# A change to a kernel

A Trainium2 kernel in raw Bass. Each change is traced through the code before it is run; then its result is given, and at the end why.

## The inputs

From the reference program:

~~~python
D_MODEL = 1024
BATCH = 1
SEQ = 256
DEPTH = 2
HYENA_WIDTH = D_MODEL // 2
HYENA_ORDER = 2
SHORT_CONV = 3
FILTER_EMB = 33
FILTER_HIDDEN = 64
HYENA_TARGET = 1e-2
FAST_DECAY_PCT = 0.3
SLOW_DECAY_PCT = 1.5
N_DIFF_HEADS = 4
DIFF_HEAD_DIM = 64
DIFF_V_DIM = 2 * DIFF_HEAD_DIM
QK_WIDTH = N_DIFF_HEADS * 2 * DIFF_HEAD_DIM
ATTN_WIDTH = N_DIFF_HEADS * DIFF_V_DIM
ROPE_THETA = 10000.0
Q_BLOCK = 128
N_BRANCHES = 2
IN_WIDTH = 3 * HYENA_WIDTH + 2 * QK_WIDTH + ATTN_WIDTH + N_BRANCHES * D_MODEL
D_FF = 2752
N_EXPERTS = 8
TOP_K = 2
MOE_BLOCK = 128
N_DENSE = (DEPTH + 1) // 2
N_MOE = DEPTH // 2
RMS_EPS = 1e-6
kernel_name = "hybrid_hyena_diffattn_moe_encoder"
F32 = jnp.float32
~~~

## The kernel

This version passes the check below. Parts that the changes do not touch are left out, as marked.

~~~python
from contextlib import ExitStack
import numpy as np
import concourse.bass as bass
from concourse import mybir
ALU = mybir.AluOpType
ACT = mybir.ActivationFunctionType
AX_X = mybir.AxisListType.X
F32 = mybir.dt.float32
F32R = mybir.dt.float32r
I32 = mybir.dt.int32
P = 128
D = 1024
# ... lines 13 to 24 left out
CHUNK = 256
NCH = FF // CHUNK
TAIL = FF - NCH * CHUNK
MIX_SLABS = 28
FFN_SLABS = 36
# ... lines 30 to 37 left out
FIRST = {("mix", 0): 0, ("ffn", 0): MIX_SLABS, ("mix", 1): MIX_SLABS + FFN_SLABS,
         ("ffn", 1): 2 * MIX_SLABS + FFN_SLABS}
STAGES = [("mix", 0), ("ffn", 0), ("mix", 1), ("ffn", 1)]
LENGTH = {"mix": MIX_SLABS, "ffn": FFN_SLABS}
# ... lines 42 to 46 left out
PLACE = {("mix", 0): 0, ("ffn", 0): MIX_SLABS, ("mix", 1): MIX_SLABS + FFN_PLACES, ("ffn", 1): 2 * MIX_SLABS + FFN_PLACES}
def raw_place(stage, p):
    return PLACE[stage] + (p if stage[0] == "mix" else ffn_place(p))
# ... lines 50 to 53 left out
def width_of(stage, p):
    return FFN_WIDTHS[p % FFN_SLABS] if stage[0] == "ffn" else SLAB
FFN_WIDTHS = [4 * CHUNK] * 4 + [SLAB] * 27 + [8 * TAIL] * 2 + [SLAB, D, D // 2]
SLAB_AT = [P * sum(FFN_WIDTHS[:p]) for p in range(FFN_SLABS)] + [3 * FF * D]
def raw_value(stage, p):
    return 16 * (raw_place(stage, p) // RAW_SLOTS + 1)
def block_place(layer, b, p, late=False):
    if p >= FFN_SLABS:
        b, p = b + 1, p - FFN_SLABS
        return PLACE["ffn", layer] + (FFN_PLACES * b if b < NE else FFN_PLACES * (NE - 1) + FFN_SLABS) + ffn_place(p)
    return PLACE["ffn", layer] + FFN_PLACES * b + ffn_place(p, late)
def back(p, late=False):
    place = ffn_place(p, late)
    if place < RAW_SLOTS:
        return p + RAW_SLOTS - place
    place -= 2 * RAW_SLOTS if late and p in REJOINED else RAW_SLOTS
    return p - (2 * place + 1 if place < 2 else place if late and place >= LATE_SLAB else place + 2)
CHUNKS = ["v", "x1", "q", "x2", "k", "av", "g0", "g1", "g2", "g3"]
COLUMN = {"x1": 0, "x2": 512, "v": 1024, "q": 1536, "k": 2048, "av": 2560,
          "g0": 3072, "g1": 3584, "g2": 4096, "g3": 4608}
PLAN = [("hf0", [0, 1, 2, 3]), ("ht", [4, 5, 6, 7]), ("ft0", [0, 1, 2, 3]),
        ("v", [4, 5, 6, 7]), ("hf1", [0, 1, 2, 3]), ("x1", [4, 5, 6, 7]), ("ft1", [0, 1, 2, 3]),
# ... lines 76 to 86 stand in the diff
    steps = [("f1", [0]), ("f2", [1])] if layer == 0 else []
    for step in PLAN:
        if layer + 1 < DEPTH and step[0] in NEXT_HIDDEN:
            steps.append(NEXT_HIDDEN[step[0]])
        steps.append(step)
    return steps + (PLAN_MOE if layer == 1 else [])
BANKS = dict(plan(0) + plan(1))
LAST_SLAB = {}
for _i, _c in enumerate(CHUNKS):
    LAST_SLAB[_c] = 2 * _i + 1
LAST_SLAB.update({"ph0": 20, "ph1": 21, "pa0": 22, "pa1": 23, "wo0": 25, "wo1": 27})
def turns(counted):
    count, out = [0] * 8, {}
    for layer in range(DEPTH):
        for step, banks in plan(layer):
            for b in banks:
                count[b] += int(counted(step))
                out[layer, step, b] = count[b]
    return out
FILLS = turns(lambda step: step not in LAST_SLAB)
DRAINS = turns(lambda step: 1)
ROUND = 12582912.0
TWO_PI = (6.28125, 0.0019350051879882812, 3.019916050561733e-07)
PI_BELOW = 3.1415925
Q_FIRST = [0, NCH + 1]
# ... lines 112 to 118 left out
def trunk(nc, x_in, slabs, par_d, lamv_d, wf1_d, wf2_d, bf_d, wf3_d, hyb_d, nffn_d, wr_d,
# ... lines 120 to 134 left out
    def sem(name):
        if name not in semaphores:
            semaphores[name] = ctx.enter_context(nc.semaphore(name))
        return semaphores[name]
# ... lines 139 to 199 left out
    silu_done, act_done = sem("silu_done"), sem("act_done")
# ... lines 201 to 205 left out
    class Steps:
        def __init__(self, eng, name):
            self.eng, self.own, self.count, self.last = eng, sem(name), 0, None
        def do(self, ins, signal=None, value=None):
# ... lines 210 to 213 left out
            self.last = (signal, value)
        def settle(self):
            if self.last is not None:
                self.eng.wait_ge(*self.last)
    def event(name, layer):
        return sem(f"{name}_{layer}")
    def wait_filled(eng, layer, step, i):
        b = BANKS[step][i]
        if step in LAST_SLAB:
            eng.wait_ge(slab_used, FIRST["mix", layer] + LAST_SLAB[step] + 1)
        else:
            eng.wait_ge(filled[b], FILLS[layer, step, b])
    def bank(step, i):
        return PS[BANKS[step][i]]
# ... lines 228 to 233 left out
    def drain_of(layer, step, i):
        b = BANKS[step][i]
        return drained[b], DRAINS[layer, step, b]
    def wait_drained(eng, layer, step, i):
        eng.wait_ge(*drain_of(layer, step, i))
    S_MAX, S_NEG, S_SUM, S_FAC = (STAT[:, 64 + 4 * i:68 + 4 * i] for i in range(4))
    def router(dve, v, tt, ts, stt):
# ... lines 241 to 254 left out
        for tb in range(TB):
            wait_filled(dve, 1, "rt", tb)
            reduce(lg[:, tb, :], bank("rt", tb)[:, 0:2 * NE].rearrange("p (a e) -> p e a", a=2), *drain_of(1, "rt", tb))
        for tb in range(TB):
            wait_drained(dve, 1, "rt", tb)
# ... lines 260 to 284 left out
        wait_filled(dve, 1, "pos", 0)
        counted = bank("pos", 0)[:, 0:TB * NE].rearrange("p (t e) -> p t e", t=TB)
# ... lines 287 to 291 left out
        v.do(vec.tensor_copy(R["counts"][:, :], bank("pos", 0)[:, 0:(TB + 1) * NE]), *drain_of(1, "pos", 0))
    def router_ranks(dve, v, tt, ts, stt):
# ... lines 294 to 300 left out
        wait_drained(dve, 1, "pos", 0)
# ... lines 302 to 434 left out
    def _(sp):
# ... lines 436 to 439 left out
        sp.dma_start(IDENT[:, :], cst_d[:, 0:P]).then_inc(sem("ident_loaded"), 16)
# ... lines 441 to 446 left out
        for layer in range(DEPTH):
            stage, first = ("mix", layer), FIRST["mix", layer]
            for p in range(MIX_SLABS):
                slot = raw_slot(stage, p)
                put(slot, RAW[:, slot, :], slabs["mix"][layer, p], first + p - RAW_SLOTS + 1 if first + p >= RAW_SLOTS else None)
            first = FIRST["ffn", layer]
# ... lines 453 to 516 left out
        sp.wait_ge(sem("stored"), 16 * 4)
    @block.gpsimd
    def _(pool):
        g = Steps(pool, "pool_steps")
        def rstd(layer, name, src, dst, n, width):
            pool.wait_ge(event(f"{name}_ss", layer), 1)
            if width == D:
                g.do(nc.gpsimd.tensor_tensor(dst, src, STAT[:, TB:2 * TB], ALU.add))
                g.settle()
                src = dst
            g.do(nc.gpsimd.tensor_scalar(dst, src, 1.0 / width, EPS, ALU.mult, ALU.add))
            g.settle()
            s = event(f"{name}_rstd", layer)
            g.do(nc.gpsimd.tensor_tensor(dst, dst, HALF[:, 0:n], ALU.pow), s, 1)
        g.do(nc.gpsimd.memset(LO_SUM[0:LCAP, :].bitcast(F32), 0.0), sem("lo_zeroed"), 1)
        g.do(nc.gpsimd.memset(HALF[:, :], -0.5))
        g.settle()
        for layer in range(DEPTH):
            if layer:
                wait_drained(pool, layer - 1, "fht", 3)
                load_parameters(pool, layer)
            rstd(layer, "norm_mix", STAT[:, 0:TB], STAT[:, 4:4 + TB], TB, D)
            rstd(layer, "q", STAT[:, 8:24], STAT[:, 24:40], 16, DH)
# ... lines 540 to 545 stand in the diff
                g.do(nc.gpsimd.tensor_tensor(STAT[:, 80 + 2 * (h % 2):82 + 2 * (h % 2)], STAT[:, 84:86],
                                             HALF[:, 0:TB], ALU.pow), event("o_rstd", layer), h + 1)
            if layer + 1 < DEPTH:
                wait_filled(pool, layer, "yT", 1)
                load_hidden(pool, layer + 1)
            if layer == 1:
                wait_filled(pool, layer, "yaT", 1)
                pool.dma_start(R["g_row"][:, :], nffn_d.to_broadcast([P, D])).then_inc(sem("moe_loaded"), 16)
                pool.dma_start(R["wr"][:, :, :], wr_d.rearrange("(k p) e -> p k e", p=P)).then_inc(sem("moe_loaded"), 16)
                pool.dma_start(R["moec"][:, :], moec_d).then_inc(sem("moe_loaded"), 16)
            rstd(layer, "norm_ffn", STAT[:, 0:TB], STAT[:, 4:4 + TB], TB, D)
            if layer == 0:
                g.do(nc.gpsimd.memset(X_SQUARED[:, 0, :], 0.0), sem("zeros_ready"), 1)
        pool.wait_ge(y_free, 32)
        nc.gpsimd.memset(R["y_lo"][:, :].bitcast(F32), 0.0).then_inc(sem("y_lo_ready"), 2)
        pool.wait_ge(sem("rows_known"), 1)
        for tb in range(TB):
            pool.wait_ge(sem("h_scaled"), tb + 1)
            for k in range(TOPK):
                pool.indirect_dma_start(slot_h, bass.IndirectOffsetOnAxis(R["rowi"][:, k, tb:tb + 1], 0), HG[:, tb, :], None)\
                    .then_inc(sem("slots_filled"), 16)
        pool.wait_ge(y_free, 16 * LIGHT + 32)
# ... lines 568 to 575 left out
    def _(act):
# ... lines 577 to 586 left out
        def split_to(last, stage):
            first = FIRST[stage]
            while done[0] <= min(last, first + LENGTH[stage[0]] - 1):
                n = done[0]
                p = n - first
                split(n, raw_value(stage, p), raw_slot(stage, p), n % SPLIT_SLOTS, width_of(stage, p), raw_half(stage, p))
                done[0] += 1
        for layer in range(DEPTH):
            stage = ("mix", layer)
            first = FIRST[stage]
            def ahead(step):
                split_to(first + LAST_SLAB[step] + 2, stage)
# ... lines 599 to 623 left out
            for step, _ in PLAN:
                if layer + 1 < DEPTH and step in ("wo0", "wo1"):
                    sine(layer + 1, int(step[2]))
                if step in LAST_SLAB:
                    ahead(step)
                elif step == "mTa":
                    ahead("pa1")
                if step == "ht":
                    for i in range(4):
                        wait_filled(act, layer, "ht", i)
                        for j in range(2):
                            kd = 2 * i + j
                            copy(HTH[:, kd, :], bank("ht", i)[:, j * T:(j + 1) * T], event("ht_hi", layer), kd + 1,
                                 scale=PAR[:, PAR_GM + kd:PAR_GM + kd + 1])
                    split_to(first + 2, stage)
# ... lines 639 to 642 left out
                if step in ("v", "x1", "x2"):
                    c = ("v", "x1", "x2").index(step)
# ... lines 645 to 649 left out
                        evac(step, i, UPAD[:, c % 2, i, 1:T + 1].rearrange("p (i t) -> p t i", t=TB),
                             bank(step, i)[:, 0:T].rearrange("p (t i) -> p t i", t=TB))
                elif step in ("q", "k", "av"):
                    if step == "q":
                        act.wait_ge(event("fpm", layer), 4)
                    c = ("q", "k", "av").index(step)
                    for tb in range(TB):
                        evac(step, tb, QKV[:, c, tb, :])
                elif step in ("vT", "x1T", "x2T"):
                    c = ("x1T", "x2T", "vT").index(step)
                    for tb in range(TB):
                        evac(step, tb, XV[:, c, tb, :])
                elif step in ("g0", "g1", "g2", "g3"):
                    c = int(step[1])
                    for tb in range(TB):
                        wait_filled(act, layer, step, tb)
                        a.do(nc.scalar.activation(GATES[:, tb, c // 2, (c % 2) * 512:(c % 2 + 1) * 512],
                                                  bank(step, tb)[:, :], ACT.Sigmoid), *drain_of(layer, step, tb))
                elif step in ("qT", "kT"):
                    act.wait_ge(event("conv_done", layer), 12)
                    dst = QT if step == "qT" else KT
                    for i in range(2):
# ... lines 672 to 677 stand in the diff
                    for c in range(2):
                        for tb in range(TB):
                            k = 2 * c + tb
                            a.do(nc.scalar.activation(R["e"][:, tb, c, :], bank(step, c)[:, tb * T:(tb + 1) * T],
                                                      ACT.Exp, scale=DH ** -0.5, bias=S_NEG[:, k:k + 1],
                                                      accum_out=S_SUM[:, k:k + 1]),
                                 *(drain_of(layer, step, c) if tb else (None, None)))
                elif step[:2] == "aT":
                    evac(step, 0, R["aT"][:, :, :].rearrange("p a b -> p (a b)"))
                elif step in ("av0", "av1", "av2", "av3"):
                    h = int(step[2])
                    wait_filled(act, layer, step, 0)
                    if h >= 2:
                        act.wait_ge(event("o_rstd", layer), h - 1)
                    for tb in range(TB):
                        a.settle()
                        a.do(nc.scalar.activation(SQUARES[:, :], bank(step, 0)[:, tb * DV:(tb + 1) * DV], ACT.Square,
                                                  accum_out=STAT[:, 56 + 2 * (h % 2) + tb:57 + 2 * (h % 2) + tb]),
                             *((event("o_ss", layer), h + 1) if tb == 1 else (None, None)))
                elif step in ("yT", "yaT", "mTa", "mTb", "fht"):
                    if step == "fht":
                        break
                    at = 4 if step in ("yaT", "mTb") else 0
                    for i in range(len(BANKS[step])):
# ... lines 702 to 705 left out
            first = FIRST[stage]
            def turned_h(i):
                wait_filled(act, layer, "fht", i)
                for j in range(2):
                    kd = 2 * i + j
                    copy(HTH[:, kd, :], bank("fht", i)[:, j * T:(j + 1) * T], event("fht_hi", layer), kd + 1,
# ... lines 712 to 720 left out
            split_to(first, stage)
            for half in range(2):
# ... lines 723 to 725 left out
                if half == 0:
                    split_to(first + 1, stage)
                elif layer == 0:
                    split_to(first + 2, stage)
# ... lines 730 to 733 left out
            if layer == 1:
                split_to(first + 2, stage)
# ... lines 736 to 746 left out
            def silu(q, n, parity, width=CHUNK):
                act.wait_ge(slab_used, n + 1)
                if not isinstance(q, int) or q:
                    act.wait_ge(act_done, q)
# ... lines 751 to 784 left out
            def silu_light(q, k, parity, width=CHUNK):
                act.wait_ge(sem("lo_added"), k + 1)
                act.wait_ge(act_done, q)
# ... lines 788 to 792 left out
            def light_block(b, l):
                n0, r0 = FFN_SLABS * b + first, 0
                qb, k0 = (NCH + 1) * b + Q_FIRST[1], (NCH + 1) * l
# ... lines 796 to 828 left out
            def ffn_block(b, is_moe, spread=False, y_added=None):
# ... lines 830 to 832 left out
                qb = (NCH + 1) * b + Q_FIRST[layer] if fixed else act.snap((NCH + 1) * b + Q_FIRST[layer])
# ... lines 834 to 884 left out
            if layer == 0:
                act.wait_ge(event("norm_ffn_rstd", 0), 1)
                ffn_block(0, False)
                done[0] = FIRST["mix", 1]
# ... lines 889 to 899 left out
    def _(dve):
# ... lines 901 to 913 left out
        def split_to(last, stage):
            first = FIRST[stage]
            while done[0] <= min(last, first + LENGTH[stage[0]] - 1):
                n = done[0]
                split(n, raw_slot(stage, n - first), n % SPLIT_SLOTS, width_of(stage, n - first),
                      raw_half(stage, n - first))
                done[0] += 1
        def flat(ap):
            return ap.rearrange("p a b -> p (a b)")
        for layer in range(DEPTH):
            stage = ("mix", layer)
            first = FIRST[stage]
            def sine_arg(which, step, j):
# ... lines 927 to 935 left out
                for part in TWO_PI:
                    v.settle()
                    stt(arg, rnd, -part, arg, ALU.mult, ALU.add)
# ... lines 939 to 956 left out
            if layer == 0:
                dve.wait_ge(sem("ident_loaded"), 16)
            diagonal("norm_mix", "h_ready")
            fb, fpm = R["fb"], R["fpm"]
            def turned_h(i):
                dve.wait_ge(event("fht_hi", layer), 2 * i + 2)
                for j in range(2):
                    kd = 2 * i + j
                    stt(HTL[:, kd, :], bank("fht", i)[:, j * T:(j + 1) * T], PAR[:, PAR_GF + kd:PAR_GF + kd + 1],
                        HTH[:, kd, :].bitcast(F32), ALU.mult, ALU.subtract,
                        *(drain_of(layer, "fht", i) if j else (None, None)))
            def norm_rope(step, c, rstd_at):
# ... lines 969 to 976 left out
                split_to(first + LAST_SLAB[step] + 3, stage)
# ... lines 978 to 983 left out
                for tb in range(TB):
                    y = QKV[:, c, tb, :].rearrange("p (s d) -> p s d", d=DH)
                    x1, x2 = y[:, :, 0:32], y[:, :, 32:64]
                    cos, sin = (ROPE[:, k, tb, :].unsqueeze(1).broadcast_to([P, 8, 32]) for k in range(2))
                    t = TMP[:, tb * 512:(tb + 1) * 512].rearrange("p (k s d) -> p k s d", k=2, d=32)
                    tt(t[:, 0], x2, sin, ALU.mult)
                    tt(t[:, 1], x1, sin, ALU.mult)
                    v.settle()
                    tt(x1, x1, cos, ALU.mult)
                    tt(x2, x2, cos, ALU.mult)
                    v.settle()
                    tt(x1, x1, t[:, 0], ALU.subtract)
                    tt(x2, x2, t[:, 1], ALU.add, event(f"{step}_roped", layer), tb + 1)
# ... lines 997 to 1005 left out
            def multiply_spectra(o, kt):
                re, im = YS[:, kt, 0, :], YS[:, kt, 1, :]
                v.settle()
                tt(t0, FSP[:, kt, o, 1, :], im, ALU.mult)
                tt(t1, FSP[:, kt, o, 1, :], re, ALU.mult)
                v.settle()
                tt(re, FSP[:, kt, o, 0, :], re, ALU.mult)
                tt(im, FSP[:, kt, o, 0, :], im, ALU.mult)
                v.settle()
                tt(re, re, t0, ALU.subtract)
                tt(im, im, t1, ALU.add)
# ... lines 1017 to 1023 left out
            for step, _ in PLAN:
                if layer + 1 < DEPTH and step in ("wo0", "wo1"):
                    sine_arg(layer + 1, f"n{int(step[2]) + 1}", int(step[2]))
                if step in LAST_SLAB and step != "g3":
                    split_to(first + LAST_SLAB[step] + 2, stage)
                elif step == "mTa":
                    split_to(first + LAST_SLAB["pa1"] + 2, stage)
# ... lines 1031 to 1047 left out
                elif step == "ht":
                    for i in range(4):
                        dve.wait_ge(event("ht_hi", layer), 2 * i + 2)
                        for j in range(2):
                            kd = 2 * i + j
                            stt(HTL[:, kd, :], bank("ht", i)[:, j * T:(j + 1) * T], PAR[:, PAR_GM + kd:PAR_GM + kd + 1],
                                HTH[:, kd, :].bitcast(F32), ALU.mult, ALU.subtract,
                                *(drain_of(layer, "ht", i) if j else (None, None)))
                    v.do(vec.memset(UPAD[:, :, :, 0:1], 0.0))
                    v.do(vec.memset(UPAD[:, :, :, T + 1:T + 2], 0.0), event("pads", layer), 1)
                    split_to(first + 2, stage)
# ... lines 1059 to 1061 left out
                elif step in ("v", "x1", "x2"):
                    c = ("v", "x1", "x2").index(step)
# ... lines 1064 to 1087 left out
                elif step in ("cf0", "cf1"):
                    if step == "cf0":
                        wait_filled(dve, layer, "x2T", 1)
                    v.settle()
                    butterflies(step, YS[:, 0, :, :], YS[:, 1, :, :])
                    if step == "cf0":
                        multiply_spectra(0, 0)
                        split_to(first + LAST_SLAB["g0"] + 1, stage)
                        multiply_spectra(0, 1)
                        split_to(first + LAST_SLAB["g0"] + 2, stage)
                        even_odd_spectra(0)
                elif step in ("ci0", "ci1"):
                    o = int(step[2])
                    for tb in range(TB):
                        wait_filled(dve, layer, step, tb)
                        wait_drained(dve, layer, ("x1T", "x2T")[o], tb)
                        tt(XV[:, o, tb, :], XV[:, o, tb, :], bank(step, tb)[:, :], ALU.mult,
                           *drain_of(layer, step, tb))
                elif step[:2] == "sc":
                    h = int(step[2])
                    for c in range(2):
                        wait_filled(dve, layer, step, c)
                        v.do(vec.tensor_reduce(S_MAX[:, 2 * c:2 * c + 2],
# ... lines 1111 to 1120 stand in the diff
                    v.settle()
                    ts(S_FAC[:, 2:4], S_FAC[:, 2:4], LAM[:, 4:5], None, ALU.mult)
                    if h:
                        wait_filled(dve, layer, f"aT{h - 1}", 0)
                    v.settle()
                    for tb in range(TB):
                        ts(R["a"][:, tb, :], R["e"][:, tb, 1, :], S_FAC[:, 2 + tb:3 + tb], None, ALU.mult)
                    v.settle()
                    for tb in range(TB):
                        stt(R["a"][:, tb, :], R["e"][:, tb, 0, :], S_FAC[:, tb:tb + 1], R["a"][:, tb, :],
                            ALU.mult, ALU.add, event("a_ready", layer), 2 * h + tb + 1)
                elif step[:2] == "av" and step != "av":
                    h = int(step[2])
                    wait_filled(dve, layer, step, 0)
                    dve.wait_ge(event("o_rstd", layer), h + 1)
                    for tb in range(TB):
                        stt(QKV[:, 2, tb, h * DV:(h + 1) * DV], bank(step, 0)[:, tb * DV:(tb + 1) * DV],
                            STAT[:, 80 + 2 * (h % 2) + tb:81 + 2 * (h % 2) + tb], PAR[:, PAR_SUB:PAR_SUB + DV],
                            ALU.mult, ALU.mult, *(drain_of(layer, step, 0) if tb else (None, None)))
                elif step in ("yT", "yaT", "mTa", "mTb"):
                    at = 4 if step in ("yaT", "mTb") else 0
                    for i in range(len(BANKS[step])):
                        dve.wait_ge(event(f"{step}_hi", layer), i + 1)
# ... lines 1144 to 1151 stand in the diff
                    for tb in range(TB):
                        wait_filled(dve, layer, step, tb)
                        wait_drained(dve, layer, f"g{step[2]}", tb)
                        tt(GATES[:, tb, 0, half], GATES[:, tb, 0, half], bank(step, tb)[:, :], ALU.mult,
                           *drain_of(layer, step, tb))
                elif step[:2] == "pa":
                    half = slice(int(step[2]) * 512, int(step[2]) * 512 + 512)
                    for tb in range(TB):
                        wait_filled(dve, layer, step, tb)
                        wait_drained(dve, layer, f"g{2 + int(step[2])}", tb)
                        v.settle()
                        tt(TMP[:, 0:512], GATES[:, tb, 1, half], bank(step, tb)[:, :], ALU.mult,
                           *drain_of(layer, step, tb))
                        v.settle()
                        tt(GATES[:, tb, 0, half], GATES[:, tb, 0, half], TMP[:, 0:512], ALU.add,
                           event("merged", layer), 2 * int(step[2]) + tb + 1)
                elif step[:2] == "wo":
                    if step == "wo1":
                        turned_h(0)
                        turned_h(1)
                        if layer == 1:
                            dve.wait_ge(sem("wr_hi_ready"), 1)
                            tt(R["wr_parts"][:, :, 1, :], R["wr"][:, :, :], R["wr_parts"][:, :, 0, :].bitcast(F32), ALU.subtract,
                               sem("wr_lo_ready"), 1)
                        split_to(FIRST["ffn", layer] + 1, ("ffn", layer))
# ... lines 1177 to 1182 left out
            first = FIRST[stage]
            if layer == 0:
                split_to(first + 2, stage)
# ... lines 1186 to 1192 left out
            def last(ap):
# ... lines 1194 to 1196 left out
            def mult(q, parity, width=CHUNK):
                dve.wait_ge(silu_done, q + 1)
                for tb in range(tbs):
                    up = gate_up_bank(tb, parity)[0:rows, width:2 * width]
                    silu, to = R["silu"][0:rows, tb, 0:width], R["act"][0:rows, tb, 0:width]
                    if layer == 0:
                        ins = vec.scalar_tensor_tensor(out=to, in0=up, scalar=STAT[:, 4 + tb:5 + tb], in1=silu,
                                                       op0=ALU.mult, op1=ALU.mult)
                        if width == TAIL:
                            ins = vec.scalar_tensor_tensor(out=twice(tb), in0=last(up), scalar=STAT[:, 4 + tb:5 + tb], in1=last(silu),
                                                           op0=ALU.mult, op1=ALU.mult)
                    else:
                        ins = vec.tensor_tensor(to, silu, up, ALU.mult)
                        if width == TAIL:
                            ins = vec.tensor_tensor(twice(tb), last(silu), last(up), ALU.mult)
                ins.then_inc(act_done, 1)
# ... lines 1213 to 1240 left out
            def mult_light(q, parity, width=CHUNK):
# ... lines 1242 to 1244 left out
                if width == TAIL:
                    ins = vec.tensor_tensor(R["act"][0:LCAP, 0, TAIL:CHUNK], last(R["silu"][0:LCAP, 0, :]),
                                            PS[parity][0:LCAP, TAIL + P:2 * TAIL], ALU.mult)
                ins.then_inc(act_done, 1)
# ... lines 1249 to 1278 left out
            def light_block(b, l):
                n0, qb = FFN_SLABS * b + first, (NCH + 1) * b + Q_FIRST[1]
# ... lines 1281 to 1309 left out
            def ffn_block(b, is_moe, spread=False, y_added=None, settle=False):
# ... lines 1311 to 1313 left out
                qb = (NCH + 1) * b + Q_FIRST[layer] if fixed else dve.snap((NCH + 1) * b + Q_FIRST[layer])
# ... lines 1315 to 1386 left out
            if layer == 0:
# ... lines 1388 to 1393 left out
                done[0] = FIRST["mix", 1]
            else:
                router(dve, v, tt, ts, stt)
                picked_lo()
                split_to(first + 2, stage)
# ... lines 1399 to 1406 left out
    def _(pe):
# ... lines 1408 to 1411 left out
        def bank_free(layer, step, i):
            b = BANKS[step][i]
            if DRAINS[layer, step, b] > 1:
                pe.wait_ge(drained[b], DRAINS[layer, step, b] - 1)
        def fill(layer, step, i, ins):
            ins.then_inc(filled[BANKS[step][i]], 1)
# ... lines 1418 to 1421 left out
        def project(layer, step, n, k0, nk, start, stop, turned_w, turned_by=None, amid=None):
            s = n % SPLIT_SLOTS
            pe.wait_ge(hi_ready, n + 1)
            for k in range(nk):
                kd = k0 + k
                if turned_by and kd % 2 == 0:
                    by = turned_by[kd // 4] if len(turned_by) == 2 else turned_by[0]
                    wait_drained(pe, layer, by, kd // 2 % len(BANKS[by]))
                if turned_w:
                    for m in range(4):
                        w_hi, _ = w_parts(s, k * 512 + m * P, k * 512 + (m + 1) * P)
                        hi_terms(bank(step, m)[:, 0:T], (w_hi, w_hi), (HTH[:, kd, :], HTL[:, kd, :]), start and k == 0)
                else:
                    w_hi, _ = w_parts(s, k * 512, (k + 1) * 512)
                    for tb in range(TB):
                        tok = slice(tb * P, (tb + 1) * P)
                        hi_terms(bank(step, tb)[:, :], (HTH[:, kd, tok], HTL[:, kd, tok]), (w_hi, w_hi), start and k == 0)
            if amid:
                amid()
            pe.wait_ge(lo_ready, n + 1)
            for k in range(nk):
                kd = k0 + k
                sp_ = stop and k == nk - 1
                if turned_w:
                    for m in range(4):
                        _, w_lo = w_parts(s, k * 512 + m * P, k * 512 + (m + 1) * P)
                        ins = mm(bank(step, m)[:, 0:T], w_lo, HTH[:, kd, :], start=False, stop=sp_)
                else:
                    _, w_lo = w_parts(s, k * 512, (k + 1) * 512)
                    for tb in range(TB):
                        tok = slice(tb * P, (tb + 1) * P)
                        ins = mm(bank(step, tb)[:, :], HTH[:, kd, tok], w_lo, start=False, stop=sp_)
            ins.then_inc(slab_used, 1)
        def turn_merged(layer, step):
            half = ("mTa", "mTb").index(step)
            pe.wait_ge(event("merged", layer), 2 + 2 * half)
            for i in range(2):
                bank_free(layer, step, i)
                for j in range(4):
                    kd, tb = 4 * half + 2 * i + j // 2, j % 2
                    ins = turn(bank(step, i)[:, j * P:(j + 1) * P], GATES[:, tb, 0, kd * P:(kd + 1) * P])
                fill(layer, step, i, ins)
            if step == "mTb" and layer + 1 < DEPTH:
                pe.wait_ge(event("hidden_loaded", layer + 1), 4 * 16)
                bank_free(layer, "n1", 0)
                fill(layer, "n1", 0, mm(bank("n1", 0)[0:FH, 0:T], R["wf1"][:, :], R["zT"][:, :], start=True, stop=True))
        def hold_clock(n):
            for _ in range(n):
                mm(PS[4][:, 0:2 * P], DFT[:, 0, 0, 0, :], DFT[:, 0, 1, :, :].rearrange("p a b -> p (a b)"), start=True, stop=True)
        def turn_h(layer, i):
            for tb in range(TB):
                wait_drained(pe, layer, f"wo{i // 2}", tb)
            bank_free(layer, "fht", i)
            for j in range(4):
                kd, tb = 2 * i + j // 2, j % 2
# ... lines 1477 to 1509 stand in the diff
                elif step in ("f2", "n2"):
                    pe.wait_ge(event("sin_done", own), 1)
                elif step[:2] == "hf":
                    pe.wait_ge(event("sin_done", layer), 2)
                    pe.wait_ge(event("par_loaded", layer), 5 * 16)
                elif step[:2] == "ft":
                    pe.wait_ge(event("fpm", layer), 2 * int(step[2]) + 2)
                elif step == "ht":
                    pe.wait_ge(event("h_ready", layer), TB)
                    if layer:
                        pe.wait_ge(event("ffn_added", 0), 4)
                    if layer == 0:
                        pe.wait_ge(sem("cst_loaded"), 2 * 16)
                elif step in ("vT", "x1T", "x2T"):
                    pe.wait_ge(event("conv_done", layer), {"vT": 4, "x1T": 8, "x2T": 12}[step])
                elif step == "cf0":
                    for tb in range(TB):
                        wait_drained(pe, layer, "vT", tb)
                elif step == "cf1":
                    for tb in range(TB):
                        wait_drained(pe, layer, "ci0", tb)
                elif step[:2] == "ci":
# ... lines 1532 to 1534 left out
                elif step == "sc0":
# ... lines 1536 to 1544 left out
                elif step == "yT":
                    for tb in range(TB):
                        wait_drained(pe, layer, "ci1", tb)
                elif step == "yaT":
                    wait_drained(pe, layer, "av3", 0)
                for i in range(len(banks)):
                    bank_free(layer, step, i)
# ... lines 1552 to 1556 left out
                    elif step[:2] == "hf":
                        jt, part = i // 2, 2 * int(step[2]) + i % 2
                        ins = mm(dst[:, :], R["hdn"][:, 1, jt * P:(jt + 1) * P],
                                 R["wf3"][:, part * HW:(part + 1) * HW], start=True, stop=True)
                    elif step[:2] in ("ft", "cf"):
                        ri, par = i // 2, i % 2
                        src = R["fpm"][:, par, ri, :] if step[:2] == "ft" else \
                            XV[:, 0 if step == "cf1" else 2, par, :]
# ... lines 1565 to 1569 left out
                    elif step == "ht":
# ... lines 1571 to 1577 left out
                            ins = turn(dst[:, j * P:(j + 1) * P], CONV[:, c % 2, j, i * P:(i + 1) * P])
                    elif step in ("qT", "kT", "yT", "yaT"):
                        for j in range(4):
                            t, tb = 2 * i + j // 2, j % 2
                            col = slice(t * P, (t + 1) * P)
                            src = XV[:, 1, tb, col] if step == "yT" else \
                                QKV[:, {"qT": 0, "kT": 1, "yaT": 2}[step], tb, col]
                            ins = turn(dst[:, j * P:(j + 1) * P], src)
                    elif step[:2] == "sc":
                        h = int(step[2])
                        d = slice(i * DH, (i + 1) * DH)
                        for tb in range(TB):
                            ins = mm(dst[:, tb * T:(tb + 1) * T], QT[d, h, tb * P:(tb + 1) * P], KT[d, h, :],
                                     start=True, stop=True)
                    elif step[:2] == "aT":
                        for j in range(4):
                            kt, tb = j // 2, j % 2
                            ins = turn(dst[:, j * P:(j + 1) * P], R["a"][:, tb, kt * P:(kt + 1) * P])
                    elif step[:2] == "av":
                        h = int(step[2])
                        for j in range(4):
                            tb, kt = j // 2, j % 2
# ... lines 1600 to 1605 stand in the diff
                    bank_free(1, "rt", tb)
                pe.wait_ge(sem("wr_hi_ready"), 1)
                pe.wait_ge(sem("wr_lo_ready"), 1)
                for kd in range(KD):
                    if kd == 4:
                        turn_h(1, 2)
                        turn_h(1, 3)
                        hold_clock(2)
                    if kd % 2 == 0:
                        wait_drained(pe, 1, "fht", kd // 2)
                    for tb in range(TB):
                        tok = slice(tb * P, (tb + 1) * P)
                        both = R["wr_parts"][:, kd, :, :].rearrange("p a e -> p (a e)")
                        to = bank("rt", tb)
                        mm(to[:, 0:2 * NE], HTH[:, kd, tok], both, start=kd == 0, stop=False)
                        ins = mm(to[:, 0:NE], HTL[:, kd, tok], R["wr_parts"][:, kd, 0, :], start=False, stop=kd == KD - 1)
                        if kd == KD - 1:
                            fill(1, "rt", tb, ins)
                hold_clock(4)
                pe.wait_ge(sem("sums_ready"), 1)
                pe.wait_ge(sem("sel_ready"), 1)
                bank_free(1, "pos", 0)
                tri, ones = R["sums"][:, 0:P], R["sums"][:, P:2 * P]
                for i, terms in enumerate((((tri, 0),), ((ones, 0), (tri, 1)), ((ones, 0), (ones, 1)))):
                    for k, (m, tb) in enumerate(terms):
                        ins = mm(bank("pos", 0)[:, i * NE:(i + 1) * NE], m, R["sel"][:, tb, :],
                                 start=k == 0, stop=k == len(terms) - 1)
                fill(1, "pos", 0, ins)
# ... lines 1634 to 1656 left out
            def turn_act(q, parity):
                pe.wait_ge(act_done, q + 1)
# ... lines 1659 to 1664 left out
            def down(n, s, q, start, stop=False, tiles=((0, P), (1, P))):
                def term(left, right, first=False, last=False):
                    for j, (k, h) in enumerate(tiles):
                        for tb in range(tbs):
                            tok = slice(tb * rows, (tb + 1) * rows)
                            for half in range(2):
                                at = j * D + half * 512
                                ins = mm(PS[4 + 2 * tb + half][0:rows, :], left[0:h, k, tok], right[0:h, s, at:at + 512],
                                         start=first and k == 0, stop=last and k == 1)
# ... lines 1674 to 1680 left out
                term(R["act_hi"], LO, last=stop).then_inc(slab_used, 1)
            def down_last(n, s, q):
                def term(left, right, last=False):
                    for tb in range(tbs):
                        tok = slice(tb * rows, (tb + 1) * rows)
                        for half in range(2):
                            part = slice(half * P // 2, half * P // 2 + P // 2)
                            ins = mm(PS[4 + 2 * tb + half][0:rows, :], left[part, 1, tok], right[part, s, 0:D // 2],
                                     start=False, stop=last)
# ... lines 1690 to 1696 left out
                term(R["act_hi"], LO, last=True).then_inc(slab_used, 1)
# ... lines 1698 to 1728 left out
            def turn_act_light(q):
                pe.wait_ge(act_done, q + 1)
# ... lines 1731 to 1750 left out
            def down_last_light(n, s, q):
                def term(right, last=False):
                    for half in range(2):
                        part = slice(half * P // 2, half * P // 2 + P // 2)
                        ins = mm(PS[4 + half][:, :], R["act_hi"][part, 1, 0:2 * LCAP], right[part, s, 0:D // 2], start=False, stop=last)
# ... lines 1756 to 1760 left out
            def light_block(b, l):
                n0 = FFN_SLABS * b + first
                qb, k0 = (NCH + 1) * b + Q_FIRST[1], (NCH + 1) * l
                def slot(p):
                    return (first + p) % SPLIT_SLOTS
                for part in range(4):
                    if part % 2 == 0:
                        pe.wait_ge(g_lo_ready, 2 * b + part // 2 + 1)
                    gate_up_light(n0 + part, slot(part), 2 * part, 2, CHUNK, 0)
# ... lines 1770 to 1804 left out
            def ffn_block(b, is_moe, spread=False, y_ready=None, l=None):
                fixed = isinstance(b, int)
                n0 = FFN_SLABS * b + first if fixed else pe.snap(FFN_SLABS * b + first)
                qb = (NCH + 1) * b + Q_FIRST[layer] if fixed else pe.snap((NCH + 1) * b + Q_FIRST[layer])
                def slot(p):
                    return (first + p) % SPLIT_SLOTS
                for part in range(4):
                    if is_moe and part % 2 == 0:
                        pe.wait_ge(g_lo_ready, 2 * b + part // 2 + 1)
                    gate_up(n0 + part, slot(part), 2 * part, 2, CHUNK, qb, 0, None if is_moe else "fht")
                    if part == 1 and y_ready is not None:
                        add_y_lo(y_ready)
                    if part == 0 and not is_moe:
                        turn_h(0, 2)
                        turn_h(0, 3)
# ... lines 1820 to 1864 left out
            else:
                pick_tokens()
                hold_clock(2)
                wait_drained(pe, 1, "pos", 0)
# ... lines 1869 to 1923 left out
def ffn_slabs(gate, up, down):
# ... lines 1925 to 1929 left out
    found = [gate_up(2 * part, 2, slice(0, CHUNK)) for part in range(4)]
# ... lines 1931 to 1933 left out
    last = down[NCH * CHUNK + P:].reshape(TAIL - P, 2, D // 2).transpose(1, 0, 2)
    return np.concatenate(found + [down[NCH * CHUNK:NCH * CHUNK + P].ravel(), last.ravel()])
def kernel(**inputs):
# ... lines 1937 to 1940 left out
    for layer in range(DEPTH):
# ... lines 1942 to 1954 left out
    streamed = {"mix": np.stack([mixer_slabs(*(a[k][layer] for k in ("w_in", "w_hy_o", "w_at_o", "w_out")))
# ... lines 1956 to 1973 left out
~~~

## The check

Each version is built for the chip and then run in the instruction-level simulator with its race detector on. The run must end, and the outputs must be finite and agree with the reference within bounds. A version can fail by a data race, a semaphore race, a deadlock, NaN or inf, wrong values, a read of memory that it has not written, or a refusal by the build. The simulator fills memory that was never written with NaN and refuses most reads of bytes that still belong to an earlier tile.

## Change 1, to the kernel above

~~~diff
--- before.py
+++ after.py
@@ -76,11 +76,11 @@
         ("q", [4, 5]), ("vT", [6, 7]), ("x2", [0, 1, 2, 3]),
         ("k", [4, 5]), ("x1T", [6, 7]), ("av", [0, 1]), ("x2T", [2, 3]),
         ("cf0", [4, 5, 6, 7]), ("g0", [0, 1]), ("qT", [2, 3]), ("g1", [0, 1]), ("kT", [2, 3]),
-        ("ci0", [4, 5]), ("sc0", [6, 7]), ("g2", [0, 1]), ("aT0", [2]), ("sc1", [6, 7]), ("av0", [3]),
-        ("cf1", [0, 1, 4, 5]), ("aT1", [2]), ("sc2", [6, 7]), ("av1", [3]), ("g3", [0, 1]),
-        ("aT2", [2]), ("sc3", [6, 7]), ("av2", [3]), ("ci1", [4, 5]), ("aT3", [2]), ("yT", [0, 1]),
-        ("av3", [3]), ("ph0", [4, 5]), ("yaT", [6, 7]), ("ph1", [0, 1]), ("pa0", [2, 3]), ("mTa", [6, 7]), ("pa1", [4, 5]),
+        ("ci0", [4, 5]), ("sc0", [6, 7]), ("cf1", [2, 3, 4, 5]), ("sc1", [6, 7]), ("aT0", [2]), ("g2", [0, 1]),
+        ("sc2", [6, 7]), ("av0", [3]), ("aT1", [2]), ("av1", [4]), ("sc3", [6, 7]), ("aT2", [2]), ("g3", [0, 1]),
+        ("ci1", [4, 5]), ("aT3", [2]), ("av2", [3]), ("yT", [6, 7]), ("av3", [2]), ("ph0", [4, 5]), ("yaT", [6, 7]), ("ph1", [0, 1]), ("pa0", [2, 3]), ("mTa", [6, 7]), ("pa1", [4, 5]),
         ("mTb", [0, 1]), ("wo0", [2, 3]), ("wo1", [4, 5]), ("fht", [6, 7, 2, 3])]
+BEGUN_AT = {"cf1": "g2", "av1": "g3"}
 PLAN_MOE = [("rt", [0, 1]), ("pos", [1])]
 NEXT_HIDDEN = {"wo0": ("n1", [4]), "wo1": ("n2", [6])}
 def plan(layer):
@@ -540,6 +540,8 @@
             rstd(layer, "k", STAT[:, 8:24], STAT[:, 40:56], 16, DH)
             for h in range(NH):
                 pool.wait_ge(event("o_ss", layer), h + 1)
+                if h:
+                    g.settle()
                 g.do(nc.gpsimd.tensor_scalar(STAT[:, 84:86], STAT[:, 56 + 2 * (h % 2):58 + 2 * (h % 2)],
                                              1.0 / DV, EPS, ALU.mult, ALU.add))
                 g.settle()
@@ -672,6 +674,8 @@
                         evac(step, i, dst[:, 2 * i:2 * i + 2, :].rearrange("p a b -> p (a b)"))
                 elif step[:2] == "sc":
                     h = int(step[2])
+                    if h in (0, 3):
+                        split_to(first + LAST_SLAB["g3" if h else "g2"] + 1, stage)
                     act.wait_ge(event("neg_max", layer), h + 1)
                     if h:
                         act.wait_ge(event("a_ready", layer), 2 * h)
@@ -1111,10 +1115,10 @@
                                                bank(step, c)[:, :].rearrange("p (t k) -> p t k", t=TB), AX_X, ALU.max))
                     v.settle()
                     ts(S_NEG, S_MAX, -DH ** -0.5, None, ALU.mult, None, event("neg_max", layer), h + 1)
-                    if h == 2:
-                        multiply_spectra(1, 0)
-                    elif h == 3:
-                        split_to(first + LAST_SLAB["g3"] + 1, stage)
+                    if h in (1, 2):
+                        multiply_spectra(1, h - 1)
+                    else:
+                        split_to(first + LAST_SLAB["g3" if h else "g2"] + 1, stage)
                     for c in range(2):
                         wait_drained(dve, layer, step, c)
                     v.do(vec.reciprocal(S_FAC, S_SUM))
@@ -1144,8 +1148,7 @@
                         tt(flat(HTL[:, at + 2 * i:at + 2 * i + 2, :]), bank(step, i)[:, :],
                            flat(HTH[:, at + 2 * i:at + 2 * i + 2, :]).bitcast(F32), ALU.subtract,
                            *drain_of(layer, step, i))
-                elif step == "g3":
-                    multiply_spectra(1, 1)
+                elif step == "aT1":
                     even_odd_spectra(1)
                 elif step[:2] == "ph":
                     half = slice(int(step[2]) * 512, int(step[2]) * 512 + 512)
@@ -1477,33 +1480,7 @@
                 ins = turn(bank("fht", i)[:, j * P:(j + 1) * P], X[:, tb, kd * P:(kd + 1) * P])
             fill(layer, "fht", i, ins)
         for layer in range(DEPTH):
-            first = FIRST["mix", layer]
-            if layer == 0:
-                pe.wait_ge(sem("ident_loaded"), 16)
-            else:
-                pe.wait_ge(act_done, Q_FIRST[layer])
-            for step, banks in plan(layer):
-                if step in ("mTa", "mTb", "n1", "fht", "rt", "pos"):
-                    continue
-                if step in LAST_SLAB:
-                    last = first + LAST_SLAB[step]
-                    for i in range(len(banks)):
-                        bank_free(layer, step, i)
-                    if step in ("ph0", "pa0"):
-                        for i in range(2):
-                            wait_drained(pe, layer, "yT" if step == "ph0" else "yaT", i)
-                    if step[:2] in ("ph", "pa"):
-                        project(layer, step, last, 4 * (step[:2] == "pa"), 4, True, True, False, None,
-                                (lambda: turn_merged(layer, "mTa")) if step == "pa1" else None)
-                    else:
-                        for part in range(2):
-                            project(layer, step, last - 1 + part, 4 * part, 4, part == 0, part == 1,
-                                    step in ("v", "x1", "x2"), {"v": ("ht",), "wo0": ("mTa", "mTb")}.get(step),
-                                    (lambda: turn_merged(layer, "mTb")) if step == "wo0" and part == 0 else None)
-                            if step == "wo1" and part == 0:
-                                turn_h(layer, 0)
-                                turn_h(layer, 1)
-                    continue
+            def carry_out(step, banks):
                 own = layer + (step[0] == "n")
                 if step == "f1":
                     pe.wait_ge(event("hidden_loaded", own), 4 * 16)
@@ -1600,6 +1577,39 @@
                             ins = mm(dst[:, tb * DV:(tb + 1) * DV], R["aT"][:, kt, tb * P:(tb + 1) * P],
                                      QKV[:, 2, kt, h * DV:(h + 1) * DV], start=kt == 0, stop=kt == 1)
                     fill(layer, step, i, ins)
+            first = FIRST["mix", layer]
+            if layer == 0:
+                pe.wait_ge(sem("ident_loaded"), 16)
+            else:
+                pe.wait_ge(act_done, Q_FIRST[layer])
+            for step, banks in plan(layer):
+                if step in ("mTa", "mTb", "n1", "fht", "rt", "pos"):
+                    continue
+                if step in BEGUN_AT:
+                    begun = BEGUN_AT[step]
+                    for i in range(len(BANKS[begun])):
+                        bank_free(layer, begun, i)
+                    project(layer, begun, first + LAST_SLAB[begun] - 1, 0, 4, True, False, False)
+                if step in LAST_SLAB:
+                    last = first + LAST_SLAB[step]
+                    for i in range(len(banks)):
+                        bank_free(layer, step, i)
+                    if step in ("ph0", "pa0"):
+                        for i in range(2):
+                            wait_drained(pe, layer, "yT" if step == "ph0" else "yaT", i)
+                    if step[:2] in ("ph", "pa"):
+                        project(layer, step, last, 4 * (step[:2] == "pa"), 4, True, True, False, None,
+                                (lambda: turn_merged(layer, "mTa")) if step == "pa1" else None)
+                    else:
+                        for part in range(step in BEGUN_AT.values(), 2):
+                            project(layer, step, last - 1 + part, 4 * part, 4, part == 0, part == 1,
+                                    step in ("v", "x1", "x2"), {"v": ("ht",), "wo0": ("mTa", "mTb")}.get(step),
+                                    (lambda: turn_merged(layer, "mTb")) if step == "wo0" and part == 0 else None)
+                            if step == "wo1" and part == 0:
+                                turn_h(layer, 0)
+                                turn_h(layer, 1)
+                    continue
+                carry_out(step, banks)
             first = FIRST["ffn", layer]
             if layer == 1:
                 for tb in range(TB):
~~~

### Trace

1. Hunks in order.
 - PLAN: `cf1` moves to banks 2,3,4,5, `av1` to 4, `yT` to 6,7 and `av3` to 2. The order of the `sc`/`aT`/`av`/`g` steps changes, and `BEGUN_AT` is new.
 - Pool: one more `g.settle()` before the write of STAT[:, 84:86] for h > 0.
 - ACT: `split_to` at sc0 (g2) and sc3 (g3).
 - DVE at `sc`: `multiply_spectra(1, h - 1)` for h = 1, 2, and `split_to` for h = 0, 3.
 - DVE: `even_odd_spectra(1)` moves to aT1.
 - PE: the step loop moves below `carry_out`.
 - PE: the first half of g2 is issued before cf1 and the first half of g3 before av1, both in banks 0,1.

2. PE order from the new PLAN: ci0, sc0, [g2 part 0], cf1, sc1, aT0, g2 part 1, sc2, av0, aT1, [g3 part 0], av1, sc3, aT2, g3 part 1, ci1, aT3, av2, yT, av3, ph0. ACT and DVE walk the same PLAN with their own branches.

3. Can another step touch banks 0,1 while g2 or g3 is half accumulated? Between g2 part 0 and part 1 come cf1 (2-5), sc1 (6,7) and aT0 (2). Between the g3 parts come av1 (4), sc3 (6,7) and aT2 (2). None uses 0 or 1. Part 0 has `start` True at k == 0 and part 1 has it False. `range(step in BEGUN_AT.values(), 2)` starts at 1 for g2 and g3, so no slab runs twice. `bank_free(layer, begun, i)` waits for g1's drain, then for g2's. These banks are sound.

4. Slab numbers: LAST_SLAB g2 = 17, g3 = 19. Part 0 of g2 reads slab 16, which `split_to` at step g1 (15 + 2 = 17) has produced on both engines. Part 0 of g3 reads slab 18. Sc0 splits up to 18 on ACT and DVE, so it is ready too. `slab_used` still rises in order: 16, 17, 18, 19. SPLIT_SLOTS is not printed. With three slots, slab 18 needs slab 15 (g1, already issued); with two it needs slab 16, which PE issues before cf1 and which waits on nothing later on DVE. Slab 20 at sc3 would need 17 or 18, both issued before sc3. No cycle appears for either count.

5. Could the bank moves deadlock?
 - cf1 on 2,3 waits for kT's drain on ACT; on 4,5 it waits for ci0's on DVE.
 - aT0 on 2 waits for cf1's drain; DVE handles cf1 before sc1.
 - av0 on 3 follows cf1's drain.
 - av1 on 4 also follows cf1's drain, and ci1 on 4 follows av1's. DVE handles av1 before sc3 and ci1.
 - yT on 6,7 follows sc3's drain on ACT; yaT follows yT's.
 - av3 on 2 follows aT3's drain.
 Each wait points to earlier work.

6. The softmax chain. DVE at sc1 waits `wait_filled(dve, layer, f"aT{h - 1}", 0)`, that is aT0. PE issues aT0 right after sc1 and needs only a_ready 2 from sc0. At sc2 DVE waits for aT1; PE reaches it through av0, which needs the aT0 copy, and ACT makes that copy before its g2 and sc2. At sc3 DVE waits for aT2, which needs a_ready 6 from sc2 and the aT1 copy. No cycle. `R["a"]` is rewritten only after the previous transposes have filled their bank, so that buffer remains guarded.

7. Spectra: cf1 on DVE makes YS, sc1 multiplies kt 0, sc2 multiplies kt 1, then aT1 runs `even_odd_spectra(1)`. All three are before ci1, and `multiply_spectra` settles before reading. The waits of ci on PE are at left-out lines 1532-1534; the DVE production order is right in any case. Pool: the extra `g.settle()` waits only on an earlier Pool instruction's signal, so it can neither race nor block.

8. The buffer between the aT and av steps is a single one. ACT writes it with `evac(step, 0, R["aT"][:, :, :].rearrange("p a b -> p (a b)"))`, the whole buffer for every head. PE reads it in av with `R["aT"][:, kt, tb * P:(tb + 1) * P]`. Neither line has a head index. What keeps the aT{h+1} copy behind the av{h} matmuls?
 - Old order: aT0, av0, aT1, av1, aT2, av2, aT3, av3. PE's fill of aT{h+1} came after av{h}. The Trainium skill's TensorE page says matmuls start and complete in program order, so ACT's wait for that fill implied that av{h} had finished reading.
 - New order, h = 0: av0 is before aT1. Guarded.
 - h = 1: av1 is before sc3 and aT2. Guarded.
 - h = 2: aT2, g3, ci1, aT3, av2. Here aT3 precedes av2, so the guard is gone.

9. Following h = 2 by hand. ACT copies aT2 from bank 2 to `R["aT"]` and increments drained[2]. PE's aT3 runs `bank_free` on bank 2, passes once aT2 is drained, writes four transposes and increments filled[2]. PE then issues av2, whose `bank_free` concerns bank 3 (av0's drain, long past). ACT, finished with g3's sigmoids, goes to aT3 in its own PLAN walk, before its av2 branch, and overwrites all of `R["aT"]` as soon as aT3 has filled. The aT3 copy follows that fill but has no printed wait for av2's fill, while av2 reads the same bytes.

10. Can an unseen wait order the pair? The PE waits for av are in left-out lines 1536-1544, and the body of `evac` is left out too. A PE wait for aT2's drain is already met and leaves the read free against the aT3 write. A PE wait covering aT3's drain would order them, but av2 would then multiply head 3's probabilities by head 2's values, `QKV[:, 2, kt, h * DV:(h + 1) * DV]` with h = 2. An ACT wait for av2 before the aT3 copy is the only one that would save the data. The printed aT branch passes only the step, index and destination, and no such wait was needed when PE order supplied it. The diff adds none.

11. Remaining places: bank 3 holds av2 after av0's drain and is free. STAT[:, 56:60] alternates by head, and ACT's `o_rstd` wait for h >= 2 remains. av3 reads `R["aT"]` after the aT3 copy, and nothing overwrites it afterwards. These close.

12. Ranking: the one fault found is that aT3's copy into the single `R["aT"]` overtakes av2's reads. The missing edge exists on every schedule, in both layers, first in layer 0. A race detector would report the unordered ACT write against the PE read before any output is compared; wrong head-2 attention is the consequence behind it. No deadlock precedes it by steps 4 to 6. The forecast is a data race on `R["aT"]`.

Verdict before the run: it fails with a data race (chance of passing: 4 in 100).

### Result

The version failed with a data race.

~~~text
RaceCondition: Single-core race (core 0)
WRITE(aT) without proper synchronization with prior op READ(aT) which is PE instruction #755, but this WRITE is only synchronized with PE instructions through #754.
Prior Instruction I-7414 :  PE Matmult wait:S[bank_drained3]>=10 out=[dt.float32@bank3_set:[[512, 128], [1, 128]]] in=[dt.float32@qkv_set+2304:[[3072, 128], [1, 128]], dt.float32@aT_set:[[512, 128], [1, 128]]] start_tensor_calc=True stop_tensor_calc=False tile_size=(128, 128) tile_position=(0, 0) 
Current Instruction I-2561 : ACT Activation wait:S[bank_filled2]>=12 out=[dt.float32@aT_set:[[512, 128], [1, 512]]] in=[dt.float32@bank2_set:[[512, 128], [1, 512]], 0, 1, 0] func=ActivationFunctionType.Copy  update:S[bank_drained2]++1
~~~

## Trying a fix

Steps 8 to 10 found it: PE #755, waiting on `bank_drained3`>=10, is av2's read; the ACT write on `bank_filled2`>=12 is aT3's copy, synchronized only through #754. Swapping the two `PLAN` entries restores av2 before aT3 for every engine; other heads already keep that order.

~~~diff
--- before.py
+++ after.py
@@ -79,5 +79,5 @@
         ("ci0", [4, 5]), ("sc0", [6, 7]), ("cf1", [2, 3, 4, 5]), ("sc1", [6, 7]), ("aT0", [2]), ("g2", [0, 1]),
         ("sc2", [6, 7]), ("av0", [3]), ("aT1", [2]), ("av1", [4]), ("sc3", [6, 7]), ("aT2", [2]), ("g3", [0, 1]),
-        ("ci1", [4, 5]), ("aT3", [2]), ("av2", [3]), ("yT", [6, 7]), ("av3", [2]), ("ph0", [4, 5]), ("yaT", [6, 7]), ("ph1", [0, 1]), ("pa0", [2, 3]), ("mTa", [6, 7]), ("pa1", [4, 5]),
+        ("ci1", [4, 5]), ("av2", [3]), ("aT3", [2]), ("yT", [6, 7]), ("av3", [2]), ("ph0", [4, 5]), ("yaT", [6, 7]), ("ph1", [0, 1]), ("pa0", [2, 3]), ("mTa", [6, 7]), ("pa1", [4, 5]),
         ("mTb", [0, 1]), ("wo0", [2, 3]), ("wo1", [4, 5]), ("fht", [6, 7, 2, 3])]
 BEGUN_AT = {"cf1": "g2", "av1": "g3"}
~~~

PE now issues av2 before aT3, so aT3's fill of bank 2 comes after av2's reads and ACT's copy waits for that fill. The steps use banks 3 and 2, so every per-bank fill and drain count stays. ACT's av2 branch now precedes its aT3 copy but waits only for earlier work, so no cycle appears. The remaining risk is a second fault in left-out waits that the first race hid. Chance of passing: 87 in 100.

The patched version passed the check.

The pass confirms that av2 ahead of aT3 removes the reported race, and that no fault the check can find lay behind it on this input; the patched version was not run on a chip. The patch cures the fault and adds no wait. It gives up only the placing of aT3's transposes before av2, while the early g2 and g3 halves and the new banks stay. A wait for av2's fill before the copy in ACT's printed `aT` branch would also order the pair; that was not run.

## Why change 1 failed

The rule comes from the code and the message: when a PE increment alone releases the refill of a buffer that PE reads, the buffer's last read must stand before that increment. Before the change, av2 preceded aT3 in `PLAN`, and the TensorE page's program order for matmuls protected the single buffer without any wait of its own.

A chip could be harmed: engines run independently, so ACT may overwrite aT during or before av2's reads, giving wrong head-2 attention (not run).

The trace in hindsight. The forecast was right. Step 8 decided it, by comparing the order of aT{h+1} and av{h} head by head, and step 9 followed the release through bank 2. One detail lacks support: step 10 places the PE waits for av in "left-out lines 1536-1544"; those lines follow `elif step == "sc0":` and may hold them, but their place is not known from print. Step 11 is wrong that nothing overwrites `R["aT"]` after av3: layer 1's aT0 copy writes it again, released by a PE fill that follows layer 0's av3 in program order, so that place is still guarded. The message settles step 10's doubt, since the write was found unordered after the read: no left-out wait orders the pair. Steps 4, 7 and 10 leaned on unprinted lines or sizes; the patched version's pass, with the same `BEGUN_AT` and bank choices, supports steps 3 to 6.

To carry over. When a step plan is reordered, check for each buffer that is written again that its last reader, if it is a compute instruction such as a matmul, still precedes, on the same engine, the compute instruction whose increment releases the next overwrite, or that another wait or an explicit drain orders the overwrite after that reader, for every reuse and not only the first.
